# A change to a kernel

A Trainium2 kernel in raw Bass for eight cores. Each change is traced through the code before it is run; then its result is given, and at the end why.

## The inputs

From the reference program:

~~~python
D_MODEL = 1024
BATCH = 16
SEQ = 256
DEPTH = 1
DEC_BATCH = 2
DEC_SEQ = 1024
PAST_LEN = 256
GRID_W = 64
HEAD_DIM = 64
H_A = 8
H_B = 8
KV_B = 2
G_B = H_B // KV_B
W_A = H_A * HEAD_DIM
W_B = H_B * HEAD_DIM
KV_W_B = KV_B * HEAD_DIM
MIX_WIDTH = W_A + W_B
IN_WIDTH = 3 * W_A + W_B + 2 * KV_W_B
NA_ROWS = 8
NA_COLS = 16
SWA_WINDOW = 128
BLOCK = 128
D_FF = 2816
ROPE_THETA = 10000.0
EPS = 1e-6
NEG_INF = -1e30
def setup_inputs(seed: int = 0) -> dict:
    key = jax.random.key(seed)
    ks = jax.random.split(key, 24)
    nrm = lambda k, shape, s: jax.random.normal(k, shape, jnp.float32) * s
    gain = lambda k, shape: 1.0 + 0.01 * jax.random.normal(k, shape, jnp.float32)
    return {
        'x_prompt': nrm(ks[0], (BATCH, SEQ, D_MODEL), 1.0),
        'x_sample': nrm(ks[1], (DEC_BATCH, DEC_SEQ, D_MODEL), 1.0),
        'cache_a_k': nrm(ks[2], (DEC_BATCH, DEPTH, PAST_LEN, H_A, HEAD_DIM), 1.0),
        'cache_a_v': nrm(ks[3], (DEC_BATCH, DEPTH, PAST_LEN, H_A, HEAD_DIM), 1.0),
        'cache_b_k': nrm(ks[4], (DEC_BATCH, DEPTH, PAST_LEN, KV_B, HEAD_DIM), 1.0),
        'cache_b_v': nrm(ks[5], (DEC_BATCH, DEPTH, PAST_LEN, KV_B, HEAD_DIM), 1.0),
        'c': nrm(ks[6], (DEC_BATCH, D_MODEL), 1.0),
        'c_ctx': nrm(ks[7], (D_MODEL,), 1.0),
        'w_mod': nrm(ks[8], (DEPTH, D_MODEL, 6 * D_MODEL), 0.5 * D_MODEL ** -0.5),
        'b_mod': nrm(ks[9], (DEPTH, 6 * D_MODEL), 0.01),
        'g_mix_pre': gain(ks[10], (DEPTH, D_MODEL)),
        'g_mix_post': gain(ks[11], (DEPTH, D_MODEL)),
        'g_ffn_pre': gain(ks[12], (DEPTH, D_MODEL)),
        'g_ffn_post': gain(ks[13], (DEPTH, D_MODEL)),
        'w_in': nrm(ks[14], (DEPTH, D_MODEL, IN_WIDTH), D_MODEL ** -0.5),
        'rpb_a': nrm(ks[15], (DEPTH, H_A, 2 * NA_ROWS - 1, 2 * NA_COLS - 1), 0.1),
        'sink_b': nrm(ks[16], (DEPTH, KV_B, G_B), 0.5),
        'g_grp_a': gain(ks[17], (DEPTH, W_A)),
        'g_grp_b': gain(ks[18], (DEPTH, W_B)),
        'w_out': nrm(ks[19], (DEPTH, MIX_WIDTH, D_MODEL), MIX_WIDTH ** -0.5),
        'w_up': nrm(ks[20], (DEPTH, D_MODEL, 2 * D_FF), D_MODEL ** -0.5),
        'conv_w': nrm(ks[21], (DEPTH, 3, 2 * D_FF), 3 ** -0.5),
        'conv_b': nrm(ks[22], (DEPTH, 2 * D_FF), 0.01),
        'w_down': nrm(ks[23], (DEPTH, D_FF, D_MODEL), D_FF ** -0.5),
    }
~~~

## The kernel

This version passes the check below. Parts that the changes do not touch are left out, as marked.

~~~python
import numpy as np
import concourse.bass as bass
import concourse.mybir as mybir
from concourse.bass_utils import run_bass_kernel_spmd
F32 = mybir.dt.float32
BF16 = mybir.dt.bfloat16
AF = mybir.ActivationFunctionType
ALU = mybir.AluOpType
EPS = 1e-6
NEG = -30000.0
D = 1024
NW = 768
NO = 258
NKB = 514
DFF = 2816
NPAIR = 22
NWU = 14
NH2 = 772
HBW = 1161
SWW = 774
IN_SPECS = [
    ("xp", [512, D]), ("xw", [NW, D]), ("xh", [2, D]),
# ... lines 23 to 29 left out
OUT_SPECS = [
# ... lines 31 to 34 left out
class Sem:
    def __init__(self, nc, name, plan):
        self.h = nc.alloc_semaphore(name)
        self.name = name
        self.plan = plan
        self.n = 0
    def tick(self, key, n=1):
        self.n += n
        self.plan[(self.name, key)] = self.n
        return n
    def at(self, key):
        return self.plan[(self.name, key)] if self.plan["full"] else self.plan.get((self.name, key), 1)
class Eng:
    def __init__(self, e):
        self.e = e
        self.seen = {}
    def wait_ge(self, sem, key):
        v = sem.at(key)
        if self.seen.get(sem.name, 0) < v:
            self.e.wait_ge(sem.h, v)
            self.seen[sem.name] = v
class Arena:
    def __init__(self, nc, lo, hi):
        self.nc, self.pos, self.hi = nc, lo, hi
    def take(self, name, shape, dtype, align=32):
        size = int(np.prod(shape[1:])) * mybir.dt.size(dtype)
        t = self.nc.alloc_sbuf_tensor_at(name, list(shape), dtype, offset=self.pos)
        self.pos += (size + align - 1) // align * align
        assert self.pos <= self.hi, (name, self.pos, self.hi)
        return t
def h2col(t):
    return 128 * t + t // 2 + (1 if t >= 4 else 0)
PAIRS_O = [4, 5, 6, 7, 0, 1, 2, 3]
UNITS_O = [(i, part) for i in PAIRS_O for part in (("c0", "c1", "b1", "b2") if i >= 4 else ("c0", "c1", "u1", "u2", "u3"))]
NUP = 16
def oa_segs(part):
    return {
        "c0": (258, [("C", 0, 0, 258, 0)]),
        "c1": (258, [("C", 1, 0, 258, 0)]),
        "u1": (452, [("W", 0, 0, 129, 0), ("W", 1, 0, 257, 129), ("W", 5, 193, 258, 386), ("W", 5, 0, 1, 451)]),
        "u2": (451, [("W", 2, 0, 258, 0), ("W", 4, 65, 258, 258)]),
        "u3": (258, [("W", 3, 0, 258, 0)]),
        "b1": (388, [("B", 0, 0, 129, 0), ("B", 1, 0, 257, 129), ("X", 0, 0, 258, 386)]),
        "b2": (386, [("B", 2, 1, 258, 0), ("B", 3, 129, 258, 257)]),
    }[part]
def unit_of(u):
    return (u // 8, u % 8, None) if u < NUP else (2,) + UNITS_O[u - NUP]
def first_of_pair(u):
    return u < NUP or unit_of(u)[2] == "c0"
def last_of_pair(u):
    return u < NUP or unit_of(u)[2] in ("b2", "u3")
def pair_no(u):
    return u if u < NUP else NUP + PAIRS_O.index(unit_of(u)[1])
def group_no(n):
    return n // 4
def attn(lo, hi):
    out, late = [], []
    for u in range(lo, hi + 2):
        st = []
        if u < hi:
            st.append(("qk", u))
        if u - 2 >= lo:
            st.append(("pv", u - 2))
            if last_of_pair(u - 2):
                n = pair_no(u - 2)
                st.append(("fin", n))
                if n % 4 == 3:
                    late.append((len(out) + 1, ("gn", n // 4)))
        st += [x for k, x in late if k == len(out)]
        out.append(st)
    out.append([x for k, x in late if k == len(out)])
    return out
def norm(i):
    return [("nq", i), ("nr", i), ("nx", i)]
def schedule():
    s = norm(0) + [("nq", 1), ("nr", 1), ("nx", 1), ("tp", 0)] + norm(2) + [("tp", 1)] + norm(3) + [("tp", 2), ("tp", 3)]
    s += [("cm", 2), ("cm", 3), ("cm", 0), ("cm", 1), ("mod", 0, 0)]
    s += [("kv", t) for t in range(4)] + [("K", t) for t in range(4)]
    for c in range(4):
        s += [("qa", c), ("KT", c)]
    s += [("V", t) for t in range(4)]
    s += [("qb", 0), ("nq", 4), ("nq", 5), ("qb", 1), ("nr", 4), ("nr", 5), ("nx", 4), ("qb", 2), ("nx", 5), ("nq", 6), ("nq", 7), ("tp", 4), ("qb", 3)]
    rows_in = [[("tp", 5), ("nr", 6), ("nr", 7), ("nx", 6), ("nq", 8), ("nq", 9)], [("tp", 6), ("nx", 7), ("nr", 8), ("mod", 1, 0)],
               [("tp", 7), ("nx", 8), ("nr", 9)], [("tp", 8), ("nx", 9)], [("tp", 9), ("mod", 1, 1)]]
    wp = [("kaW", c, 0) for c in range(4)] + [("kaW", c, 1) for c in range(4)] + [("qbO", c) for c in range(4)]
    wp += [("kbW", 0), ("kbW", 1), ("vbW",), ("vx",)] + [("qaO", c) for c in range(4)] + [("vaW", t) for t in range(6)] + [("gt", 4), ("gt", 5)]
    pa = attn(0, NUP)
    done = 0
    for k, st in enumerate(pa):
        s += st
        if k < len(rows_in):
            s += rows_in[k]
        if k >= 2:
            upto = (k - 1) * len(wp) // (len(pa) - 2)
            s += wp[done:upto]
            done = upto
    more = {}
    for y in range(4):
        k = 6 + 8 * y
        for d, x in ((0, [("wo", y, 0)]), (4, [("wo", y, 1), ("cm", 6 + y)]), (6, [("rs", y)]), (7, [("res", y), ("nq", 10 + y)]), (9, [("nr", 10 + y)]),
                     (10, [("nx", 10 + y)]), (12, [("t2", y)])):
            more.setdefault(k + d, []).extend(x)
    oa = attn(NUP, NUP + len(UNITS_O))
    for k, st in enumerate(oa):
        s += st + more.pop(k, [])
    s += [("gt", 10), ("gt", 11)]
    for k in sorted(more):
        s += more[k]
    s += [("m2P",)]
    s += [("wo", 6, 0), ("wo", 6, 1), ("wo", 4, 0), ("res", 6), ("wo", 4, 1)] + norm(14) + [("wo", 5, 0), ("res", 4), ("wo", 5, 1)] + norm(15)
    s += [("up", 0), ("res", 5), ("t2", 6), ("up", 1)] + norm(16) + [("t2", 4), ("up", 2), ("t2", 5)]
    return s
SCHED = schedule()
UP_PP = [3, 0, 1, 2]
def bank_table():
    banks, before, owner = {}, {}, {}
    tn = pn = sn = an = 0
    for st in SCHED:
# ... lines 153 to 157 left out
        elif k == "KT" or k == "tp" and st[1] < 4:
            b = (2 + tn % 2,)
            tn += 1
        elif k in ("K", "kv", "qa", "V", "qb"):
            b = (4 + pn % 4,)
            pn += 1
        elif k in ("qk", "gn"):
# ... lines 165 to 187 left out
        before[st] = prev
    return banks, before, owner
BANKS, BEFORE, LAST_OWNER = bank_table()
def evict_table():
    ev, n = {}, 0
    for st in SCHED:
# ... lines 194 to 197 left out
        elif k in ("qaO", "kaW", "vbW", "vx", "vaW"):
# ... lines 199 to 203 left out
EV = evict_table()
ROPES = [st for st in SCHED if st[0] in ("qbO", "kbW")]
Y_OF_NORM = {10: 0, 11: 1, 12: 2, 13: 3, 14: 6, 15: 4, 16: 5}
NORM_OF_Y = {y: i for i, y in Y_OF_NORM.items()}
def emit(nc, plan):
    di = {n: nc.dram_tensor(n, list(sh), F32, kind="ExternalInput") for n, sh in IN_SPECS}
    do = {n: nc.dram_tensor(n, list(sh), F32, kind="ExternalOutput") for n, sh in OUT_SPECS}
    gscr = nc.dram_tensor("gscr", [2, 2, 2, 512], F32, kind="Internal")
    pp = [nc.alloc_psum_tensor("pp%d" % i, [128, 1024], F32) for i in range(4)]
    ps = [pp[i // 2].ap()[:, 512 * (i % 2):512 * (i % 2) + 512] for i in range(8)]
    psb = [pp[i // 2].ap().bitcast(BF16)[:, 1024 * (i % 2):1024 * (i % 2) + 1024] for i in range(8)]
    pe, act, dve, pool, sp = Eng(nc.tensor), Eng(nc.scalar), Eng(nc.vector), Eng(nc.gpsimd), Eng(nc.sync)
    def sem(name):
        return Sem(nc, name, plan)
    pe_tp, pe_cm, pe_pj, pe_qk, pe_pv, pe_gn, pe_wo, pe_up, pe_down = (
        sem("pe_" + x) for x in ("tp", "cm", "pj", "qk", "pv", "gn", "wo", "up", "down"))
    act_norm, act_ev, act_attn, act_y, act_ffn = (sem("act_" + x) for x in ("norm", "ev", "attn", "y", "ffn"))
    dve_norm, dve_ev, dve_attn, dve_y, dve_ffn = (sem("dve_" + x) for x in ("norm", "ev", "attn", "y", "ffn"))
    pool_cast, pool_rope, pool_sq, pool_gate, pool_a = (sem("pool_" + x) for x in ("cast", "rope", "sq", "gate", "a"))
    l_id, l_cst, l_rope, l_ckv, l_swm, l_wo, l_wd, l_xh = (sem("l_" + x) for x in ("id", "cst", "rope", "ckv", "swm", "wo", "wd", "xh"))
    l_xp = [sem("l_xp%d" % i) for i in range(4)]
    l_xw = [sem("l_xw%d" % i) for i in range(6)]
# ... lines 226 to 231 left out
    s_k, s_kv, s_v = sem("s_k"), sem("s_kv"), sem("s_v")
# ... lines 233 to 242 left out
    AB = keep.take("AB", [128, 2, 2, 16], F32)
    smN = keep.take("smN", [128, 4, 4], F32)
    smY = keep.take("smY", [128, 4, 4], F32)
    xP = keep.take("xP", [128, 4, D], F32)
    xO = keep.take("xO", [128, 2, D], F32)
    xH = keep.take("xH", [2, D], F32)
# ... lines 249 to 260 left out
    wo = wo_.take("wo", [128, 8, D], BF16)
# ... lines 262 to 266 left out
    QT_O = q.take("QT_O", [128, 8, NO], BF16)
    KT_W = q.take("KT_W", [128, 4, NW], BF16)
    KB_W = q.take("KB_W", [128, NKB], BF16, 64)
    V_W = q.take("V_W", [128, 6, 512], BF16)
    V_B = q.take("V_B", [128, 512], BF16)
    V_X = q.take("V_X", [128, 128], BF16)
    KT_C = q.take("KT_C", [128, 5, 256], BF16)
    V_C = q.take("V_C", [128, 2, 640], BF16)
# ... lines 275 to 277 left out
    PT = [a.take("PT%d" % i, [128, 2, 512], BF16) for i in range(4)]
    k_lo = a.pos
    OT = [a.take("OT%d" % i, [128, 4, NO], F32) for i in range(2)]
    g_ = Arena(nc, k_lo, a.pos)
    graw = g_.take("graw", [2, 2, 512], F32)
    ytmp2 = Arena(nc, k_lo + 4 * NO * 4, a.pos).take("ytmp2", [2, D], F32)
# ... lines 284 to 288 left out
    sq = a.take("sq", [128, 4, NO], BF16, 64)
# ... lines 290 to 293 left out
    ytmp = [a.take("ytmp%d" % i, [128, D], F32) for i in range(2)]
    yjunk = [a.take("yjunk%d" % i, [128, 512], BF16) for i in range(2)]
    xn_lo = a.pos
    xn = [a.take("xn%d" % i, [128, D], BF16) for i in range(2)]
# ... lines 298 to 305 left out
    stg_kv = kv_.take("stg_kv", [128, 4, 256], F32)
# ... lines 307 to 315 left out
    QT_P = p_.take("QT_P", [128, 8, 512], BF16)
    KT_P = p_.take("KT_P", [128, 5, 512], BF16)
    V_P = p_.take("V_P", [128, 4, 640], BF16)
# ... lines 319 to 323 left out
    HB = [hb_.take("HB%d" % i, [128, 2, HBW], BF16) for i in range(2)]
# ... lines 325 to 327 left out
    h2T = h2_.take("h2T", [128, 8, NH2], BF16)
    sw_ = Arena(nc, tail + 9344 + 12352, END)
    SWM = sw_.take("SWM", [128, SWW], BF16)
# ... lines 331 to 343 left out
    gcol = cst[:, 206:238].rearrange("p (w n) -> p w n", w=2)
    bcol = cst[:, 238:302].rearrange("p (w a n) -> p w a n", w=2, a=2)
    def on_act(i):
        return i < 4 or i < 10 and i % 2 == 0 or i > 14
    def norm_rows(i):
        if i < 4:
            return xP[:, i, :], 128
        if i < 10:
            t = i - 4
            return (xO[:, t - 2, :] if t in (2, 3) else xws[t if t < 2 else t - 2][:]), 128
        return y_rows(Y_OF_NORM[i])[0:2]
    def y_rows(y):
        if y < 4:
            return xP[:, y, :], 128, 0
        if y < 6:
            return xO[:, y - 4, :], 128, 1
        return xH[0:2, :], 2, 1
    wup_v = di["w_up"].ap()
    MOD_SLOT = {2: 0, 3: 1, 0: 2, 1: 3}
    def mod_slot(jc):
        return MOD_SLOT[jc] if jc < 4 else jc % 2
    def tensor_program():
        def bank_free(st):
            for p in BEFORE.get(st, []):
# ... lines 368 to 386 left out
                elif EV[p] == "act":
                    pe.wait_ge(act_ev, p)
                else:
                    pe.wait_ge(dve_ev, p)
        def transposes(st, i):
            p = norm_rows(i)[1]
            pe.wait_ge(l_id, "all")
            pe.wait_ge(dve_norm, ("xn", i))
            for kc in range(8):
                b, o = (BANKS[st][0], kc) if len(BANKS[st]) == 1 else (BANKS[st][kc % 2], kc // 2)
                ins = pe.e.transpose(out=psb[b][:, o * 128:o * 128 + p], in_=xn[i % 2][0:p, kc * 128:(kc + 1) * 128], identity=identb[0:p, 0:p])
            ins.then_inc(pe_tp.h, pe_tp.tick(st))
        def contract(pb, lhsT, rhs, first=None):
            for kc in range(8):
                if first is not None:
                    pe.wait_ge(first[kc], (first[8], kc))
                ins = pe.e.matmul(pb, lhsT=lhsT(kc), rhs=rhs(kc), start=(kc == 0), stop=(kc == 7))
            return ins
# ... lines 405 to 444 left out
        def condition(st):
            jc = st[1]
            pe.wait_ge(act_norm, "sT")
            pe.wait_ge(l_wm[mod_slot(jc)], jc)
            for ct in range(4):
                o = (jc % 2) * 8 + ct * 2
                for kc in range(8):
                    ins = pe.e.matmul(ps[BANKS[st][0]][:, o:o + 2], lhsT=wm[mod_slot(jc)][:, kc, ct * 128:(ct + 1) * 128], rhs=sT[:, kc, :],
                                      start=(kc == 0), stop=(kc == 7))
            ins.then_inc(pe_cm.h, pe_cm.tick(st))
        def gate(st):
            jc = st[1]
            pe.wait_ge(l_wm[mod_slot(jc)], jc)
            for kc in range(8):
                ins = pe.e.matmul(ps[BANKS[st][0]][0:2, :], lhsT=sT[:, kc, :], rhs=wm[mod_slot(jc)][:, kc, :], start=(kc == 0), stop=(kc == 7))
            ins.then_inc(pe_cm.h, pe_cm.tick(st))
        def scores(st):
# ... lines 462 to 465 left out
            if s < 2:
                if u == 0:
                    for t in range(4):
                        pe.wait_ge(act_ev if EV[("KT", t)] == "act" else dve_ev, ("KT", t))
                        pe.wait_ge(act_ev if EV[("qb", t)] == "act" else dve_ev, ("qb", t))
                for k2 in range(2):
                    for p in range(2):
                        lo = 64 * p
                        ins = pe.e.matmul(ps[b[p]][:, k2 * 256:(k2 + 1) * 256], lhsT=KT_P[lo:lo + 64, kc, s * 256 + k2 * 128:s * 256 + (k2 + 1) * 128],
                                          rhs=QT_P[lo:lo + 64, i, s * 256:(s + 1) * 256], start=True, stop=True)
                ins.then_inc(pe_qk.h, pe_qk.tick(u))
                return
            width, runs = oa_segs(part)
# ... lines 479 to 556 left out
        def up_part(u, lo, hi):
            g, gv = u // 2, u % 2
            pu = pp[UP_PP[u % 4]]
            for kc in range(8):
                ins = pe.e.matmul(pu[:, lo:hi], lhsT=wu[g % NWU][:, kc, gv, :], rhs=h2T[:, kc, lo:hi], start=(kc == 0), stop=(kc == 7))
            return ins
        for st in SCHED:
# ... lines 564 to 630 left out
    def y_banks(y):
        if y < 7:
            return [ps[BANKS[("wo", y, hf)][0]] for hf in range(2)]
        b = 2 * UP_PP[(y - 7) % 4]
        return [ps[b], ps[b + 1]]
# ... lines 636 to 665 left out
        if k == "vbW":
            return plain(V_B[:], pb[:, :])
        return plain(V_X[0:2, :], pb[0:2, 0:128])
    def h2_cols(y, kc):
        st = ("t2", y)
        src = psb[BANKS[st][kc % 2]][:, kc // 2 * 128:kc // 2 * 128 + (2 if y == 6 else 128)]
        return h2T[:, kc, 514:NH2:257] if y == 6 else h2T[:, kc, h2col(y):h2col(y) + 128], src
    def scalar_program():
        def scaled(o, i):
            return act.e.activation(out=o, in_=i, func=AF.Copy, scale=0.125)
        def plain(o, i):
            return act.e.activation(out=o, in_=i, func=AF.Copy)
        def norm_squares(i):
            rows_, p = norm_rows(i)
            sm = smN[0:p, i % 4, :]
            if i < 4:
                act.wait_ge(l_xp[i], "in")
            elif i < 10:
                act.wait_ge(l_xw[i - 4], "in")
            else:
                act.wait_ge(dve_y, ("x", Y_OF_NORM[i], 1))
            if i >= 4:
                act.wait_ge(dve_norm, ("xn", i - 4))
            act.e.activation(out=(junk_a if i < 10 else junk)[0:p, :], in_=rows_, func=AF.Square, accum_out=sm[:, 0:1]).then_inc(act_norm.h, act_norm.tick(("ssq", i)))
        def norm_root(i):
            p = norm_rows(i)[1]
            sm = smN[0:p, i % 4, :]
            act.wait_ge(dve_norm, "eps")
            act.wait_ge(act_norm if on_act(i) else dve_norm, ("ssq", i))
            if not on_act(i):
                act.wait_ge(dve_norm, ("xn", i - 4))
            act.e.activation(out=sm[:, 1:2], in_=sm[:, 0:1], func=AF.Ln, scale=1.0 / D, bias=epsb[0:p, 0:1]).then_inc(act_norm.h, act_norm.tick(("ln", i)))
            act.wait_ge(act_norm, ("ln", i))
            act.e.activation(out=sm[:, 1:2], in_=sm[:, 1:2], func=AF.Exp, scale=-0.5).then_inc(act_norm.h, act_norm.tick(("rstd", i)))
        def post_squares(y, hf, pe_sem, junk_):
            p = 2 if y == 6 else 128
            act.wait_ge(pe_sem, (y, hf))
            act.wait_ge(dve_y, ("x", PRIOR[y], 1))
            act.e.activation(out=junk_[hf][0:p, :], in_=y_banks(y)[hf][0:p, :], func=AF.Square,
                             accum_out=smY[0:p, y % 4, hf:hf + 1]).then_inc(act_y.h, act_y.tick(("ysq", y, hf)))
        def post_rstd(y):
            sm = smY[0:2 if y == 6 else 128, y % 4, :]
            act.wait_ge(dve_y, ("half", y))
            if y < 4:
                act.wait_ge(dve_y, ("ysq", y, 1))
            else:
                act.wait_ge(act_y, ("ysq", y, 1))
            act.e.activation(out=sm[:, 3:4], in_=sm[:, 1:2], func=AF.Ln, scale=1.0 / D, bias=sm[:, 2:3]).then_inc(act_y.h, act_y.tick(("yln", y)))
            act.wait_ge(act_y, ("yln", y))
            act.e.activation(out=sm[:, 3:4], in_=sm[:, 3:4], func=AF.Exp, scale=-0.5).then_inc(act_y.h, act_y.tick(("yrs", y)))
        act.wait_ge(l_cst, "all")
        act.e.activation(out=sT[:], in_=condT, func=AF.Silu).then_inc(act_norm.h, act_norm.tick("sT"))
        act.e.activation(out=esT[:], in_=sinkT, func=AF.Exp).then_inc(act_norm.h, act_norm.tick("es"))
        for st in SCHED:
            k = st[0]
# ... lines 721 to 737 left out
            elif k == "fin":
# ... lines 739 to 747 left out
                R = Rb[n % 2][:, 0:w]
# ... lines 749 to 768 left out
            elif k == "wo":
                if st[1] >= 4:
                    post_squares(st[1], st[2], pe_wo, yjunk)
                    if st[2] == 1:
                        post_rstd(st[1])
            elif k == "gt" and st[1] >= 10:
                act.wait_ge(pe_cm, st)
                act.e.activation(out=graw[:, st[1] % 2, :], in_=ps[BANKS[st][0]][0:2, :], func=AF.Copy).then_inc(act_norm.h, act_norm.tick(st))
            elif k == "t2" and st[1] >= 4:
                y = st[1]
                act.wait_ge(pe_tp, st)
                act.wait_ge(dve_norm, "AB1")
                for kc in range(1, 8, 2):
# ... lines 782 to 798 left out
    PRIOR = {4: 0, 5: 1, 6: 2, 7: 3, 8: 4, 9: 5, 10: 6, 11: 7, 12: 8}
    assert all(y - PRIOR[y] == 4 for y in PRIOR)
    def vector_program():
        def scaled(o, i):
            return dve.e.tensor_scalar_mul(out=o, in0=i, scalar1=0.125)
        def plain(o, i):
            return dve.e.tensor_copy(out=o, in_=i)
        def norm_squares(i):
            rows_, p = norm_rows(i)
            if i >= 10:
                dve.wait_ge(pool_rope, "end")
                dve.wait_ge(dve_y, ("x", Y_OF_NORM[i], 1))
            else:
                dve.wait_ge(l_xw[i - 4], "in")
            dve.wait_ge(act_norm, ("rstd", i - 4))
            dve.e.scalar_tensor_tensor(out=junk[0:p, :], in0=rows_, scalar=1.0, in1=rows_, op0=ALU.mult, op1=ALU.mult,
                                       accum_out=smN[0:p, i % 4, 0:1]).then_inc(dve_norm.h, dve_norm.tick(("ssq", i)))
        def norm_scale(i):
            rows_, p = norm_rows(i)
            dve.wait_ge(act_norm, ("rstd", i))
            if i >= 2:
                dve.wait_ge(pe_tp, ("tp", i - 2) if i - 2 < 10 else ("t2", Y_OF_NORM[i - 2]))
            dve.e.tensor_scalar_mul(out=xn[i % 2][0:p, :], in0=rows_, scalar1=smN[0:p, i % 4, 1:2]).then_inc(dve_norm.h, dve_norm.tick(("xn", i)))
        def modulate(dst, w, kc, rr):
            return dve.e.tensor_scalar(out=dst, in0=dst, scalar1=AB[:, w, 0, 2 * kc + rr:2 * kc + rr + 1],
                                       scalar2=AB[:, w, 1, 2 * kc + rr:2 * kc + rr + 1], op0=ALU.mult, op1=ALU.add)
        def scales(w):
            dve.wait_ge(dve_norm, ("cm", 6 * w + 3))
            dve.e.scalar_tensor_tensor(out=AB[:, w, 0, :], in0=AB[:, w, 0, :], scalar=1.0, in1=gcol[:, w, :],
                                       op0=ALU.add, op1=ALU.mult).then_inc(dve_norm.h, dve_norm.tick("AB%d" % w))
        def post_gate(y, hf, yt):
            p, rr = (y_rows(y) if y < 7 else y_rows(y - 7))[1:3]
            which, sl = 0 if y < 7 else 1, slice(hf * 512, (hf + 1) * 512)
            sm, bank = smY[0:p, y % 4, :], y_banks(y)[hf][0:p, :]
            half = lambda: dve.e.tensor_scalar(out=sm[:, 2:3], in0=sm[:, 0:1], scalar1=1.0 / D, scalar2=EPS, op0=ALU.mult,
                                               op1=ALU.add).then_inc(dve_y.h, dve_y.tick(("half", y)))
            if y < 4:
                dve.wait_ge(l_gate[0], "all")
                dve.wait_ge(pe_wo, (y, hf))
                dve.e.tensor_copy(out=yt[0:p, sl], in_=bank).then_inc(dve_y.h, dve_y.tick(("yfree", y, hf)))
                dve.wait_ge(dve_y, ("yfree", y, hf))
                dve.e.scalar_tensor_tensor(out=yjunk[hf][0:p, :], in0=yt[0:p, sl], scalar=1.0, in1=yt[0:p, sl], op0=ALU.mult, op1=ALU.mult,
                                           accum_out=sm[:, hf:hf + 1]).then_inc(dve_y.h, dve_y.tick(("ysq", y, hf)))
                dve.wait_ge(dve_y, ("ysq", y, hf))
                if hf == 0:
                    half()
                dve.e.tensor_tensor(out=yt[0:p, sl], in0=yt[0:p, sl], in1=Gbc[0:p, rr, sl], op=ALU.mult).then_inc(dve_y.h, dve_y.tick(("yst", y) if hf else ("yst0", y)))
                return
            dve.wait_ge(act_y, ("ysq", y, hf))
            if hf == 0:
                half()
            dve.wait_ge(l_gate[which], "all")
            dve.e.tensor_tensor(out=yt[0:p, sl], in0=bank, in1=Gbc[0:p, rr, sl], op=ALU.mult).then_inc(dve_y.h, dve_y.tick(("yst", y) if hf else ("yst0", y)))
            plan[("dve_y", ("yfree", y, hf))] = dve_y.n
        def post_add(y, yt):
            rows_, p = y_rows(y if y < 7 else y - 7)[0:2]
            if y == 6:
                dve.wait_ge(l_xh, "in")
            dve.wait_ge(act_y, ("yrs", y))
            dve.wait_ge(dve_y, ("yst", y))
            for h in range(2):
                sl = slice(h * 512, (h + 1) * 512)
                dve.e.scalar_tensor_tensor(out=rows_[:, sl], in0=yt[0:p, sl], scalar=smY[0:p, y % 4, 3:4], in1=rows_[:, sl],
                                           op0=ALU.mult, op1=ALU.add).then_inc(dve_y.h, dve_y.tick(("x", y, h)))
        dve.e.memset(ones64[:], 1.0)
        dve.e.memset(onesb[:], 1.0)
        dve.e.memset(V_X[:], 0.0)
        dve.e.memset(epsb[:], EPS).then_inc(dve_norm.h, dve_norm.tick("eps"))
        for st in SCHED:
            k = st[0]
            if k == "nq":
                if not on_act(st[1]):
                    norm_squares(st[1])
            elif k == "nx":
                norm_scale(st[1])
            elif EV.get(st) == "dve":
                if k == "vx":
                    dve.wait_ge(dve_norm, "eps")
                evict(dve, st, scaled, plain).then_inc(dve_ev.h, dve_ev.tick(st))
            elif k == "cm":
                jc = st[1]
# ... lines 880 to 955 left out
            elif k == "wo":
                post_gate(st[1], st[2], ytmp2 if st[1] == 6 else ytmp[st[1] % 2])
            elif k == "res":
                post_add(st[1], ytmp2 if st[1] == 6 else ytmp[st[1] % 2])
            elif k == "m2P":
                dve.wait_ge(dve_norm, "AB1")
                dve.wait_ge(dve_norm, ("cm", 7))
                for t in range(4):
                    dve.wait_ge(act_ev if EV[("t2", t)] == "act" else dve_ev, ("t2", t))
                dve.e.memset(h2T[:, :, 256:514:257], 0.0)
                for kc in range(8):
                    ins = modulate(h2T[:, kc, 0:514].rearrange("p (s n) -> p s n", s=2)[:, :, 0:256], 1, kc, 0)
                ins.then_inc(dve_norm.h, dve_norm.tick("h2P"))
            elif k == "t2" and st[1] >= 4:
                y = st[1]
                dve.wait_ge(pe_tp, st)
                for kc in range(0, 8, 2):
                    dst, src = h2_cols(y, kc)
# ... lines 974 to 995 left out
    def gpsimd_program():
        def rows_4k(t, n):
            return t[:].rearrange("p (k j) n -> p k (j n)", j=n)
        def load_mod(jc):
            slot = mod_slot(jc)
            pool.e.dma_start(out=rows_4k(wm[slot], 2), in_=di["w_mod"].ap()[jc].rearrange("k p n -> p k n")).then_inc(l_wm[slot].h, l_wm[slot].tick(jc, 16))
        def load_w(k, src):
            pool.e.dma_start(out=rows_4k(w_s[k], 4 if k == "kv" else 2), in_=src.rearrange("k p n -> p k n")).then_inc(l_w[k].h, l_w[k].tick("all", 16))
        def load_hb(i):
            pool.e.dma_start(out=HB[i % 2][:].rearrange("p h n -> p (h n)"), in_=di["nabias"].ap()[i]).then_inc(l_hb[i % 2].h, l_hb[i % 2].tick(i, 16))
        def load_up(g):
            pool.e.dma_start(out=wu[g % NWU][:].rearrange("p k v n -> p (k v n)"), in_=wup_v[g]).then_inc(l_wu[g % NWU].h, l_wu[g % NWU].tick(g, 16))
        def load_down(k):
            pool.e.dma_start(out=wd[:, 2 * k:2 * k + 2, :].rearrange("p g n -> p (g n)"), in_=di["w_down"].ap()[k]).then_inc(l_wd.h, l_wd.tick("all", 16))
        pool.e.dma_start(out=identb[:], in_=di["ident"].ap()).then_inc(l_id.h, l_id.tick("all", 16))
        for jc in (2, 3, 0, 1):
# ... lines 1012 to 1017 left out
        for t in range(6):
            pool.e.dma_start(out=xO[:, t - 2, :] if t in (2, 3) else xws[t if t < 2 else t - 2][:],
                             in_=di["xw"].ap()[t * 128:(t + 1) * 128, :]).then_inc(l_xw[t].h, l_xw[t].tick("in", 16))
        nwu = 0
        for st in SCHED:
            k = st[0]
            if k in ("K", "kv", "V"):
# ... lines 1025 to 1031 left out
                else:
                    pool.e.tensor_copy(out=V_P[:, t, 512:640], in_=src[:, 128:256])
                    ins = pool.e.tensor_copy(out=kbf[t][:, 512:640], in_=src[:, 0:128])
                ins.then_inc(pool_cast.h, pool_cast.tick(st))
            elif st == ("tp", 9):
                pool.wait_ge(pe_tp, ("tp", 8))
                load_mod(4)
                load_mod(5)
                pool.e.dma_start(out=KT_C[:].rearrange("p c n -> p (c n)"), in_=di["ckt"].ap().rearrange("p c n -> p (c n)")).then_inc(l_ckv.h, l_ckv.tick("k", 16))
                pool.e.dma_start(out=V_C[:].rearrange("p c n -> p (c n)"), in_=di["cv"].ap().rearrange("p c n -> p (c n)")).then_inc(l_ckv.h, l_ckv.tick("all", 16))
            elif st == ("qaO", 3):
                pool.wait_ge(pe_pj, st)
                pool.e.dma_start(out=wo[:], in_=di["w_out"].ap().rearrange("c p n -> p c n")).then_inc(l_wo.h, l_wo.tick("all", 16))
                pool.wait_ge(pe_pj, ("KT", 3))
                pool.e.dma_start(out=SWM[:], in_=di["swmask"].ap()).then_inc(l_swm.h, l_swm.tick("all", 16))
            elif k == "gt" and st[1] < 6 or k == "cm" and st[1] >= 6:
                pool.wait_ge(pe_cm, st)
                load_mod(st[1] + 2)
            elif k in ("qbO", "kbW"):
# ... lines 1051 to 1061 left out
            elif k == "fin":
# ... lines 1063 to 1067 left out
                o_ = OT[n // 4 % 2][:, n % 4, 0:w]
                pool.e.tensor_tensor(out=sq[:, n % 4, 0:w], in0=o_, in1=o_, op=ALU.mult).then_inc(pool_sq.h, pool_sq.tick(n))
                if n == NUP - 1:
                    pool.wait_ge(pe_pv, NUP - 1)
                    load_hb(0)
                    load_hb(1)
                if n >= NUP + 2:
                    pool.wait_ge(pe_pj, LAST_PROJ)
                    for _ in range(2):
                        if nwu < 10:
                            load_up(nwu)
                            nwu += 1
                if n >= NUP + 4 and n < NUP + 6:
                    i = n - NUP - 4
                    pool.wait_ge(pe_qk, NUP + UNITS_O.index((i, "u3")))
                    load_hb(i + 2)
            elif k == "gt" and st[1] >= 10:
                hf = st[1] % 2
                pool.wait_ge(l_bg[1], "all")
                pool.wait_ge(act_norm, st)
                pool.e.tensor_tensor(out=graw[:, hf, :], in0=graw[:, hf, :], in1=bg[1][:, hf, 0, :], op=ALU.add).then_inc(pool_gate.h, pool_gate.tick(("sum", st[1])))
                pool.wait_ge(pool_gate, ("sum", st[1]))
                pool.e.tensor_tensor(out=bg[1][:, hf, 0, :], in0=graw[:, hf, :], in1=bg[1][:, hf, 1, :], op=ALU.mult).then_inc(pool_gate.h, pool_gate.tick(("gate", st[1])))
            elif st == ("wo", 5, 1):
                while nwu < 10:
                    load_up(nwu)
                    nwu += 1
# ... lines 1095 to 1106 left out
    LAST_PROJ = [st for st in SCHED if st[0] in ("qaO", "kaW", "qbO", "kbW", "vbW", "vx", "vaW")][-1]
    def sync_program():
        def load_x(dst, src, sem_):
            sp.e.dma_start(out=dst, in_=src).then_inc(sem_.h, sem_.tick("in", 16))
        sp.e.dma_start(out=cst[:], in_=di["cst"].ap()).then_inc(l_cst.h, l_cst.tick("all", 16))
        for t in range(4):
            load_x(xP[:, t, :], di["xp"].ap()[t * 128:(t + 1) * 128, :], l_xp[t])
        sp.e.dma_start(out=bg[0][:].rearrange("r h b n -> r (h b n)"), in_=di["gateb"].ap()[0]).then_inc(l_bg[0].h, l_bg[0].tick("all", 16))
        load_x(xH[:], di["xh"].ap(), l_xh)
        for st in SCHED:
            k = st[0]
            if k in ("K", "kv", "V"):
                ts = slice(st[1] * 128, (st[1] + 1) * 128)
                sp.wait_ge(act_ev if EV[st] == "act" else dve_ev, st)
                if k == "kv":
                    sp.e.dma_start(out=do["nbk"].ap()[ts, :], in_=stg_kv[:, st[1], 0:128]).then_inc(s_kv.h, s_kv.tick((st, "k"), 16))
                    sp.e.dma_start(out=do["nbv"].ap()[ts, :], in_=stg_kv[:, st[1], 128:256]).then_inc(s_kv.h, s_kv.tick("all", 16))
                elif k == "K":
                    sp.e.dma_start(out=do["nak"].ap()[ts, :], in_=stg_k[:, st[1], :]).then_inc(s_k.h, s_k.tick("all", 16))
                else:
                    sp.e.dma_start(out=do["nav"].ap()[ts, :], in_=stg_v[:, st[1], :]).then_inc(s_v.h, s_v.tick("all", 16))
            elif st == ("mod", 1, 1):
                sp.wait_ge(pe_tp, ("tp", 9))
                sp.wait_ge(dve_norm, ("ssq", 9))
                sp.e.dma_start(out=rope_q[:].rearrange("p t n -> p (t n)"), in_=di["ropeq"].ap()).then_inc(l_rope.h, l_rope.tick("q", 16))
                sp.e.dma_start(out=rope_k[:].rearrange("p t n -> p (t n)"), in_=di["ropek"].ap()).then_inc(l_rope.h, l_rope.tick("all", 16))
            elif k == "gt":
                w = st[1] // 6
# ... lines 1135 to 1158 left out
def build_program():
    plan = {"full": False}
    emit(bass.Bass("TRN2", target_bir_lowering=False), plan)
    plan["full"] = True
    nc = bass.Bass("TRN2", target_bir_lowering=False)
    emit(nc, plan)
    return nc
def _window(j):
    if j in (1, 2):
        rows = [4 * j - 4 + k for k in range(12)]
    elif j == 0:
        rows = [4, 5, 6, 7, 0, 1, 2, 3, 4, 5, 6, 7]
    else:
        rows = [8, 9, 10, 11, 12, 13, 14, 15, 8, 9, 10, 11]
    win = np.concatenate([64 * r + np.arange(64) for r in rows])
    if j >= 2:
        win[752:768] = 64 * (4 * j - 5) + np.arange(48, 64)
    return win
# ... lines 1177 to 1213 left out
def _rope(pos):
    inv = (1.0 / (10000.0 ** (np.arange(16, dtype=np.float32) / 16))).astype(np.float32)
    cos = np.zeros((64, len(pos)), np.float32)
    sin = np.zeros((64, len(pos)), np.float32)
    for d in range(64):
        ang = ((pos // 64 if d < 32 else pos % 64).astype(np.float32) * inv[d % 16]).astype(np.float32)
        cos[d] = np.cos(ang)
        sin[d] = np.sin(ang) * (-1.0 if d % 32 < 16 else 1.0)
    return np.stack([np.concatenate([cos, cos], 0), np.concatenate([sin, sin], 0)], 1)
_CACHE = {}
def kernel(x_prompt, x_sample, cache_a_k, cache_a_v, cache_b_k, cache_b_v, c, c_ctx,
# ... lines 1225 to 1260 left out
    for core in range(8):
        b, j = core // 4, core % 4
        xs = x_sample[b]
        halo = np.zeros((2, D), np.float32)
# ... lines 1265 to 1277 left out
        cv = np.concatenate([f(np.asarray(cache_a_v)[b, 0]).reshape(256, 512), f(np.asarray(cache_b_v)[b, 0]).reshape(256, 128)], 1)
# ... lines 1279 to 1290 left out
    res = run_bass_kernel_spmd(nc, in_maps, core_ids=list(range(8)))
    R = res.results
# ... lines 1293 to 1296 left out
    nbk = np.concatenate([R[i]["nbk"].reshape(2, 1, 256, 2, 64) for i in range(8)], 0)
    nbv = np.concatenate([R[i]["nbv"].reshape(2, 1, 256, 2, 64) for i in range(8)], 0)
# ... lines 1299 to 1301 left out
~~~

## The check

Each version is built for the chip and then run in the instruction-level simulator with its race detector on. The run must end, and the outputs must be finite and agree with the reference within bounds. A version can fail by a data race, a semaphore race, a deadlock, NaN or inf, wrong values, a read of memory that it has not written, or a refusal by the build. The simulator fills memory that was never written with NaN and refuses most reads of bytes that still belong to an earlier tile.

## Change 1, to the kernel above

~~~diff
--- before.py
+++ after.py
@@ -113,36 +113,36 @@
     for c in range(4):
         s += [("qa", c), ("KT", c)]
     s += [("V", t) for t in range(4)]
-    s += [("qb", 0), ("nq", 4), ("nq", 5), ("qb", 1), ("nr", 4), ("nr", 5), ("nx", 4), ("qb", 2), ("nx", 5), ("nq", 6), ("nq", 7), ("tp", 4), ("qb", 3)]
-    rows_in = [[("tp", 5), ("nr", 6), ("nr", 7), ("nx", 6), ("nq", 8), ("nq", 9)], [("tp", 6), ("nx", 7), ("nr", 8), ("mod", 1, 0)],
-               [("tp", 7), ("nx", 8), ("nr", 9)], [("tp", 8), ("nx", 9)], [("tp", 9), ("mod", 1, 1)]]
-    wp = [("kaW", c, 0) for c in range(4)] + [("kaW", c, 1) for c in range(4)] + [("qbO", c) for c in range(4)]
-    wp += [("kbW", 0), ("kbW", 1), ("vbW",), ("vx",)] + [("qaO", c) for c in range(4)] + [("vaW", t) for t in range(6)] + [("gt", 4), ("gt", 5)]
+    more = {k: [("qb", k)] for k in range(4)}
+    for j in range(6):
+        for d, x in ((1, ("nq", 4 + j)), (2, ("nr", 4 + j)), (3, ("nx", 4 + j)), (4, ("tp", 4 + j))):
+            more.setdefault(j + d, []).insert(0, x)
+    more[6].append(("mod", 1, 0))
+    more[9].append(("mod", 1, 1))
+    wp = [("kaW", c, 0) for c in range(4)] + [("gt", 4)] + [("kaW", c, 1) for c in range(4)] + [("gt", 5)] + [("qaO", c) for c in range(4)]
+    wp += [("qbO", c) for c in range(4)] + [("kbW", 0), ("kbW", 1), ("vbW",), ("cm", 6), ("vx",)]
+    wp += [("vaW", t) for t in range(3)] + [("cm", 7)] + [("vaW", t) for t in range(3, 6)]
     pa = attn(0, NUP)
     done = 0
     for k, st in enumerate(pa):
-        s += st
-        if k < len(rows_in):
-            s += rows_in[k]
-        if k >= 2:
-            upto = (k - 1) * len(wp) // (len(pa) - 2)
+        s += st + more.get(k, [])
+        if k >= 7:
+            upto = (k - 6) * len(wp) // (len(pa) - 7)
             s += wp[done:upto]
             done = upto
-    more = {}
+    more = {2: [("cm", 8)], 9: [("cm", 9)]}
     for y in range(4):
-        k = 6 + 8 * y
-        for d, x in ((0, [("wo", y, 0)]), (4, [("wo", y, 1), ("cm", 6 + y)]), (6, [("rs", y)]), (7, [("res", y), ("nq", 10 + y)]), (9, [("nr", 10 + y)]),
-                     (10, [("nx", 10 + y)]), (12, [("t2", y)])):
+        k = 4 + 8 * y
+        for d, x in ((0, [("wo", y, 0)]), (4, [("wo", y, 1)]), (6, [("rs", y)]), (7, [("res", y), ("nq", 10 + y)]), (9, [("nr", 10 + y)]),
+                     (10, [("nx", 10 + y)]), (12, [("t2", y)] + ([("m2P", 0)] if y == 1 else []))):
             more.setdefault(k + d, []).extend(x)
     oa = attn(NUP, NUP + len(UNITS_O))
-    for k, st in enumerate(oa):
+    for k, st in enumerate(oa[:-1]):
         s += st + more.pop(k, [])
-    s += [("gt", 10), ("gt", 11)]
-    for k in sorted(more):
-        s += more[k]
-    s += [("m2P",)]
-    s += [("wo", 6, 0), ("wo", 6, 1), ("wo", 4, 0), ("res", 6), ("wo", 4, 1)] + norm(14) + [("wo", 5, 0), ("res", 4), ("wo", 5, 1)] + norm(15)
-    s += [("up", 0), ("res", 5), ("t2", 6), ("up", 1)] + norm(16) + [("t2", 4), ("up", 2), ("t2", 5)]
+    assert sorted(more) == [len(oa) - 1, len(oa) + 1], more
+    s += more[len(oa) - 1] + [("gt", 10)] + more[len(oa) + 1] + [("gt", 11)] + oa[-1] + [("m2P", 1)]
+    s += [("wo", 6, 0), ("wo", 6, 1), ("wo", 4, 0), ("wo", 4, 1), ("rs", 6), ("res", 6), ("wo", 5, 0), ("rs", 4), ("res", 4), ("nq", 14), ("wo", 5, 1)]
+    s += [("nr", 14), ("nx", 14), ("nq", 15), ("rs", 5), ("nr", 15), ("nx", 15), ("up", 0), ("res", 5), ("t2", 6), ("nq", 16), ("nr", 16), ("nx", 16), ("up", 1), ("t2", 4), ("up", 2), ("t2", 5)]
     return s
 SCHED = schedule()
 UP_PP = [3, 0, 1, 2]
@@ -158,7 +158,7 @@
         elif k == "KT" or k == "tp" and st[1] < 4:
             b = (2 + tn % 2,)
             tn += 1
-        elif k in ("K", "kv", "qa", "V", "qb"):
+        elif k in ("K", "kv", "qa", "V"):
             b = (4 + pn % 4,)
             pn += 1
         elif k in ("qk", "gn"):
@@ -219,7 +219,7 @@
         sem("pe_" + x) for x in ("tp", "cm", "pj", "qk", "pv", "gn", "wo", "up", "down"))
     act_norm, act_ev, act_attn, act_y, act_ffn = (sem("act_" + x) for x in ("norm", "ev", "attn", "y", "ffn"))
     dve_norm, dve_ev, dve_attn, dve_y, dve_ffn = (sem("dve_" + x) for x in ("norm", "ev", "attn", "y", "ffn"))
-    pool_cast, pool_rope, pool_sq, pool_gate, pool_a = (sem("pool_" + x) for x in ("cast", "rope", "sq", "gate", "a"))
+    pool_cast, pool_rope, pool_sq, pool_gate, pool_halo, pool_a = (sem("pool_" + x) for x in ("cast", "rope", "sq", "gate", "halo", "a"))
     l_id, l_cst, l_rope, l_ckv, l_swm, l_wo, l_wd, l_xh = (sem("l_" + x) for x in ("id", "cst", "rope", "ckv", "swm", "wo", "wd", "xh"))
     l_xp = [sem("l_xp%d" % i) for i in range(4)]
     l_xw = [sem("l_xw%d" % i) for i in range(6)]
@@ -344,7 +344,7 @@
     gcol = cst[:, 206:238].rearrange("p (w n) -> p w n", w=2)
     bcol = cst[:, 238:302].rearrange("p (w a n) -> p w a n", w=2, a=2)
     def on_act(i):
-        return i < 4 or i < 10 and i % 2 == 0 or i > 14
+        return i < 4 or i < 10 and i % 2 == 0 or i > 13
     def norm_rows(i):
         if i < 4:
             return xP[:, i, :], 128
@@ -391,7 +391,10 @@
         def transposes(st, i):
             p = norm_rows(i)[1]
             pe.wait_ge(l_id, "all")
-            pe.wait_ge(dve_norm, ("xn", i))
+            if i == 14:
+                pe.wait_ge(pool_halo, "xn")
+            else:
+                pe.wait_ge(dve_norm, ("xn", i))
             for kc in range(8):
                 b, o = (BANKS[st][0], kc) if len(BANKS[st]) == 1 else (BANKS[st][kc % 2], kc // 2)
                 ins = pe.e.transpose(out=psb[b][:, o * 128:o * 128 + p], in_=xn[i % 2][0:p, kc * 128:(kc + 1) * 128], identity=identb[0:p, 0:p])
@@ -467,7 +470,8 @@
                 if u == 0:
                     for t in range(4):
                         pe.wait_ge(act_ev if EV[("KT", t)] == "act" else dve_ev, ("KT", t))
-                        pe.wait_ge(act_ev if EV[("qb", t)] == "act" else dve_ev, ("qb", t))
+                if 4 <= u < 8:
+                    pe.wait_ge(act_ev if EV[("qb", i - 4)] == "act" else dve_ev, ("qb", i - 4))
                 for k2 in range(2):
                     for p in range(2):
                         lo = 64 * p
@@ -666,6 +670,11 @@
         if k == "vbW":
             return plain(V_B[:], pb[:, :])
         return plain(V_X[0:2, :], pb[0:2, 0:128])
+    def x_there(eng, y):
+        if y == 6:
+            eng.wait_ge(pool_halo, "x")
+        else:
+            eng.wait_ge(dve_y, ("x", y, 1))
     def h2_cols(y, kc):
         st = ("t2", y)
         src = psb[BANKS[st][kc % 2]][:, kc // 2 * 128:kc // 2 * 128 + (2 if y == 6 else 128)]
@@ -683,7 +692,7 @@
             elif i < 10:
                 act.wait_ge(l_xw[i - 4], "in")
             else:
-                act.wait_ge(dve_y, ("x", Y_OF_NORM[i], 1))
+                x_there(act, Y_OF_NORM[i])
             if i >= 4:
                 act.wait_ge(dve_norm, ("xn", i - 4))
             act.e.activation(out=(junk_a if i < 10 else junk)[0:p, :], in_=rows_, func=AF.Square, accum_out=sm[:, 0:1]).then_inc(act_norm.h, act_norm.tick(("ssq", i)))
@@ -700,7 +709,9 @@
         def post_squares(y, hf, pe_sem, junk_):
             p = 2 if y == 6 else 128
             act.wait_ge(pe_sem, (y, hf))
-            act.wait_ge(dve_y, ("x", PRIOR[y], 1))
+            x_there(act, PRIOR[y])
+            if y in (4, 5):
+                act.wait_ge(act_y, ("ysq", {4: 6, 5: 4}[y], hf))
             act.e.activation(out=junk_[hf][0:p, :], in_=y_banks(y)[hf][0:p, :], func=AF.Square,
                              accum_out=smY[0:p, y % 4, hf:hf + 1]).then_inc(act_y.h, act_y.tick(("ysq", y, hf)))
         def post_rstd(y):
@@ -713,6 +724,8 @@
             act.e.activation(out=sm[:, 3:4], in_=sm[:, 1:2], func=AF.Ln, scale=1.0 / D, bias=sm[:, 2:3]).then_inc(act_y.h, act_y.tick(("yln", y)))
             act.wait_ge(act_y, ("yln", y))
             act.e.activation(out=sm[:, 3:4], in_=sm[:, 3:4], func=AF.Exp, scale=-0.5).then_inc(act_y.h, act_y.tick(("yrs", y)))
+        for t in (1, 3):
+            act.e.dma_start(out=xP[:, t, :], in_=di["xp"].ap()[t * 128:(t + 1) * 128, :]).then_inc(l_xp[t].h, l_xp[t].tick("in", 16))
         act.wait_ge(l_cst, "all")
         act.e.activation(out=sT[:], in_=condT, func=AF.Silu).then_inc(act_norm.h, act_norm.tick("sT"))
         act.e.activation(out=esT[:], in_=sinkT, func=AF.Exp).then_inc(act_norm.h, act_norm.tick("es"))
@@ -769,8 +782,6 @@
             elif k == "wo":
                 if st[1] >= 4:
                     post_squares(st[1], st[2], pe_wo, yjunk)
-                    if st[2] == 1:
-                        post_rstd(st[1])
             elif k == "gt" and st[1] >= 10:
                 act.wait_ge(pe_cm, st)
                 act.e.activation(out=graw[:, st[1] % 2, :], in_=ps[BANKS[st][0]][0:2, :], func=AF.Copy).then_inc(act_norm.h, act_norm.tick(st))
@@ -852,8 +863,6 @@
             plan[("dve_y", ("yfree", y, hf))] = dve_y.n
         def post_add(y, yt):
             rows_, p = y_rows(y if y < 7 else y - 7)[0:2]
-            if y == 6:
-                dve.wait_ge(l_xh, "in")
             dve.wait_ge(act_y, ("yrs", y))
             dve.wait_ge(dve_y, ("yst", y))
             for h in range(2):
@@ -870,7 +879,8 @@
                 if not on_act(st[1]):
                     norm_squares(st[1])
             elif k == "nx":
-                norm_scale(st[1])
+                if st[1] != 14:
+                    norm_scale(st[1])
             elif EV.get(st) == "dve":
                 if k == "vx":
                     dve.wait_ge(dve_norm, "eps")
@@ -956,15 +966,17 @@
             elif k == "wo":
                 post_gate(st[1], st[2], ytmp2 if st[1] == 6 else ytmp[st[1] % 2])
             elif k == "res":
-                post_add(st[1], ytmp2 if st[1] == 6 else ytmp[st[1] % 2])
+                if st[1] != 6:
+                    post_add(st[1], ytmp[st[1] % 2])
             elif k == "m2P":
+                p = st[1]
                 dve.wait_ge(dve_norm, "AB1")
                 dve.wait_ge(dve_norm, ("cm", 7))
-                for t in range(4):
+                for t in (2 * p, 2 * p + 1):
                     dve.wait_ge(act_ev if EV[("t2", t)] == "act" else dve_ev, ("t2", t))
-                dve.e.memset(h2T[:, :, 256:514:257], 0.0)
+                dve.e.memset(h2T[:, :, 257 * p + 256:257 * p + 257], 0.0)
                 for kc in range(8):
-                    ins = modulate(h2T[:, kc, 0:514].rearrange("p (s n) -> p s n", s=2)[:, :, 0:256], 1, kc, 0)
+                    ins = modulate(h2T[:, kc, 257 * p:257 * p + 256], 1, kc, 0)
                 ins.then_inc(dve_norm.h, dve_norm.tick("h2P"))
             elif k == "t2" and st[1] >= 4:
                 y = st[1]
@@ -1018,6 +1030,11 @@
         for t in range(6):
             pool.e.dma_start(out=xO[:, t - 2, :] if t in (2, 3) else xws[t if t < 2 else t - 2][:],
                              in_=di["xw"].ap()[t * 128:(t + 1) * 128, :]).then_inc(l_xw[t].h, l_xw[t].tick("in", 16))
+        for jc in (4, 5):
+            pool.wait_ge(pe_cm, ("cm", jc - 2))
+            load_mod(jc)
+        pool.e.dma_start(out=KT_C[:].rearrange("p c n -> p (c n)"), in_=di["ckt"].ap().rearrange("p c n -> p (c n)")).then_inc(l_ckv.h, l_ckv.tick("k", 16))
+        pool.e.dma_start(out=V_C[:].rearrange("p c n -> p (c n)"), in_=di["cv"].ap().rearrange("p c n -> p (c n)")).then_inc(l_ckv.h, l_ckv.tick("all", 16))
         nwu = 0
         for st in SCHED:
             k = st[0]
@@ -1033,17 +1050,15 @@
                     pool.e.tensor_copy(out=V_P[:, t, 512:640], in_=src[:, 128:256])
                     ins = pool.e.tensor_copy(out=kbf[t][:, 512:640], in_=src[:, 0:128])
                 ins.then_inc(pool_cast.h, pool_cast.tick(st))
-            elif st == ("tp", 9):
-                pool.wait_ge(pe_tp, ("tp", 8))
-                load_mod(4)
-                load_mod(5)
-                pool.e.dma_start(out=KT_C[:].rearrange("p c n -> p (c n)"), in_=di["ckt"].ap().rearrange("p c n -> p (c n)")).then_inc(l_ckv.h, l_ckv.tick("k", 16))
-                pool.e.dma_start(out=V_C[:].rearrange("p c n -> p (c n)"), in_=di["cv"].ap().rearrange("p c n -> p (c n)")).then_inc(l_ckv.h, l_ckv.tick("all", 16))
             elif st == ("qaO", 3):
                 pool.wait_ge(pe_pj, st)
                 pool.e.dma_start(out=wo[:], in_=di["w_out"].ap().rearrange("c p n -> p c n")).then_inc(l_wo.h, l_wo.tick("all", 16))
+            elif st == ("qk", 0):
                 pool.wait_ge(pe_pj, ("KT", 3))
                 pool.e.dma_start(out=SWM[:], in_=di["swmask"].ap()).then_inc(l_swm.h, l_swm.tick("all", 16))
+            elif k == "qk" and st[1] >= NUP and unit_of(st[1])[1:] in ((0, "u3"), (1, "u3")):
+                pool.wait_ge(pe_qk, st[1])
+                load_hb(unit_of(st[1])[1] + 2)
             elif k == "gt" and st[1] < 6 or k == "cm" and st[1] >= 6:
                 pool.wait_ge(pe_cm, st)
                 load_mod(st[1] + 2)
@@ -1068,19 +1083,14 @@
                 o_ = OT[n // 4 % 2][:, n % 4, 0:w]
                 pool.e.tensor_tensor(out=sq[:, n % 4, 0:w], in0=o_, in1=o_, op=ALU.mult).then_inc(pool_sq.h, pool_sq.tick(n))
                 if n == NUP - 1:
-                    pool.wait_ge(pe_pv, NUP - 1)
+                    pool.wait_ge(pe_qk, NUP - 1)
                     load_hb(0)
                     load_hb(1)
-                if n >= NUP + 2:
+                if n in (NUP + 2, NUP + 3, NUP + 5, NUP + 6, NUP + 7):
                     pool.wait_ge(pe_pj, LAST_PROJ)
                     for _ in range(2):
-                        if nwu < 10:
-                            load_up(nwu)
-                            nwu += 1
-                if n >= NUP + 4 and n < NUP + 6:
-                    i = n - NUP - 4
-                    pool.wait_ge(pe_qk, NUP + UNITS_O.index((i, "u3")))
-                    load_hb(i + 2)
+                        load_up(nwu)
+                        nwu += 1
             elif k == "gt" and st[1] >= 10:
                 hf = st[1] % 2
                 pool.wait_ge(l_bg[1], "all")
@@ -1088,6 +1098,18 @@
                 pool.e.tensor_tensor(out=graw[:, hf, :], in0=graw[:, hf, :], in1=bg[1][:, hf, 0, :], op=ALU.add).then_inc(pool_gate.h, pool_gate.tick(("sum", st[1])))
                 pool.wait_ge(pool_gate, ("sum", st[1]))
                 pool.e.tensor_tensor(out=bg[1][:, hf, 0, :], in0=graw[:, hf, :], in1=bg[1][:, hf, 1, :], op=ALU.mult).then_inc(pool_gate.h, pool_gate.tick(("gate", st[1])))
+            elif st == ("res", 6):
+                pool.wait_ge(l_xh, "in")
+                pool.wait_ge(act_y, ("yrs", 6))
+                pool.wait_ge(dve_y, ("yst", 6))
+                pool.e.tensor_scalar_mul(out=ytmp2[:], in0=ytmp2[:], scalar1=smY[0:2, 2, 3:4]).then_inc(pool_halo.h, pool_halo.tick("t"))
+                pool.wait_ge(pool_halo, "t")
+                pool.e.tensor_tensor(out=xH[:], in0=xH[:], in1=ytmp2[:], op=ALU.add).then_inc(pool_halo.h, pool_halo.tick("x"))
+            elif st == ("nx", 14):
+                pool.wait_ge(pool_halo, "x")
+                pool.wait_ge(act_norm, ("rstd", 14))
+                pool.wait_ge(pe_tp, ("t2", Y_OF_NORM[12]))
+                pool.e.tensor_scalar_mul(out=xn[0][0:2, :], in0=xH[:], scalar1=smN[0:2, 14 % 4, 1:2]).then_inc(pool_halo.h, pool_halo.tick("xn"))
             elif st == ("wo", 5, 1):
                 while nwu < 10:
                     load_up(nwu)
@@ -1109,22 +1131,25 @@
         def load_x(dst, src, sem_):
             sp.e.dma_start(out=dst, in_=src).then_inc(sem_.h, sem_.tick("in", 16))
         sp.e.dma_start(out=cst[:], in_=di["cst"].ap()).then_inc(l_cst.h, l_cst.tick("all", 16))
-        for t in range(4):
+        for t in (0, 2):
             load_x(xP[:, t, :], di["xp"].ap()[t * 128:(t + 1) * 128, :], l_xp[t])
         sp.e.dma_start(out=bg[0][:].rearrange("r h b n -> r (h b n)"), in_=di["gateb"].ap()[0]).then_inc(l_bg[0].h, l_bg[0].tick("all", 16))
         load_x(xH[:], di["xh"].ap(), l_xh)
         for st in SCHED:
             k = st[0]
-            if k in ("K", "kv", "V"):
+            if k in ("K", "V"):
                 ts = slice(st[1] * 128, (st[1] + 1) * 128)
                 sp.wait_ge(act_ev if EV[st] == "act" else dve_ev, st)
-                if k == "kv":
-                    sp.e.dma_start(out=do["nbk"].ap()[ts, :], in_=stg_kv[:, st[1], 0:128]).then_inc(s_kv.h, s_kv.tick((st, "k"), 16))
-                    sp.e.dma_start(out=do["nbv"].ap()[ts, :], in_=stg_kv[:, st[1], 128:256]).then_inc(s_kv.h, s_kv.tick("all", 16))
-                elif k == "K":
+                if k == "K":
                     sp.e.dma_start(out=do["nak"].ap()[ts, :], in_=stg_k[:, st[1], :]).then_inc(s_k.h, s_k.tick("all", 16))
                 else:
                     sp.e.dma_start(out=do["nav"].ap()[ts, :], in_=stg_v[:, st[1], :]).then_inc(s_v.h, s_v.tick("all", 16))
+                if st == ("V", 3):
+                    for t in range(4):
+                        ts = slice(t * 128, (t + 1) * 128)
+                        sp.wait_ge(act_ev if EV[("kv", t)] == "act" else dve_ev, ("kv", t))
+                        sp.e.dma_start(out=do["nbk"].ap()[ts, :], in_=stg_kv[:, t, 0:128]).then_inc(s_kv.h, s_kv.tick(("k", t), 16))
+                        sp.e.dma_start(out=do["nbv"].ap()[ts, :], in_=stg_kv[:, t, 128:256]).then_inc(s_kv.h, s_kv.tick("all", 16))
             elif st == ("mod", 1, 1):
                 sp.wait_ge(pe_tp, ("tp", 9))
                 sp.wait_ge(dve_norm, ("ssq", 9))
~~~

### Trace

1. Hunks in order.
 - `schedule`: norms 4–9, `qb`, `gt`, `cm`, `wo`, `m2P` and the tail are reordered; `rs` is added for y 6, 4, 5.
 - `bank_table`: `qb` leaves the `4 + pn % 4` rotation.
 - New semaphore `pool_halo`; `on_act(14)` becomes true.
 - `transposes`, `x_there`, `post_squares`: the halo waits move to `pool_halo`; yjunk waits are added.
 - `scores`: the `qb` wait becomes per unit.
 - ACT issues the xP 1 and 3 loads; `post_rstd` leaves `wo`.
 - DVE drops `nx` 14 and `res` 6; `m2P` is split.
 - GpSimd: earlier loads of mod 4/5, KT_C, V_C and SWM; moved HB and wu loads; halo arithmetic on `ytmp2`, `xH`, `xn[0]`.
 - SP: xP 0 and 2 only; the `kv` stores follow `("V", 3)`.

2. Does the schedule's assertion hold? `attn(16, 52)` has 38 loop entries plus one, so `len(oa)` = 39. For y=3, k=28 gives keys 28, 32, 34, 35, 37, 38, 40. The loop over `oa[:-1]` pops 0..37, leaving [38, 40]. For pa, 19 entries: k=18 gives 12*34//12 = 34, so all of `wp` is emitted.

3. Do the window projections precede their inputs? Step 6 is nq9, nr8, nx7, tp6, then `("mod", 1, 0)`. At k=7, upto = 2: two `kaW(c,0)`. At k=8, upto = 5: the other two and gt 4. At k=9, upto = 8, after tp9 and `("mod", 1, 1)`: the first `kaW(c,1)`. Each half follows its modulation.

4. Norm chain 4–9: nx6 (step 5) waits tp4 (step 4); nq8 on ACT (step 5) waits xn4 (step 3); nr9 waits xn5 (step 4). No engine waits on a later stage.

5. `qb` inside the prompt attention: `qb` c is placed after step c, and `scores` waits `("qb", i - 4)` for u = 4..7, at steps 4..7. Units 12..15 read chunks 4..7 as well, but PE already made those waits. The bank `qb` now takes falls in a left-out branch, as does `bank_free`; no verdict rests on it.

6. mod 4/5: slots 0 and 1, last read by cm 2 and cm 3. `pool.wait_ge(pe_cm, ("cm", jc - 2))` waits exactly those. PE reaches cm 2 after tp 0–3, which need loads already issued, so there is no cycle. KT_C and V_C lose the tp 8 wait; whether the `q` arena overlays anything still live then is in left-out allocation lines.

7. wo load: it still waits `("qaO", 3)`, but `qbO`, `kbW` and `vbW` now come after that. Does `wo` (16 KiB) overlay the qb or kv weights? The arena's bounds are left out. The printed order `kaW` then `qaO` does finish those two projections before the load. Open, not a finding.

8. SWM waits `("KT", 3)` as before, only sooner. HB: at fin 15 GpSimd waits `pe_qk` 15 in place of `pe_pv` 15. In the same branch the squares of `o_` come first, and pair 15's output comes from its pv, so that product is downstream of PE's pv 15. HB 2 and 3: `unit_of(u)[1:]` gives (0,"u3") and (1,"u3"), the same units the removed lookup named, and the wait is on that same qk. wu: five trips of two make 10, at or later than the old trips, with the `LAST_PROJ` wait kept.

9. `m2P`: p=0 covers columns 0..255 with zero column 256; p=1 covers 257..512 with 513. `h2col` gives 0, 128, 257, 385. p=0 sits at key 24 after t2 1, and cm 9 is at key 9, so AB1 can exist. `"h2P"` ticks twice; the full pass holds the final value, so a wait on it covers both halves.

10. Halo add on GpSimd: it waits `l_xh`, yrs 6 and yst 6; the multiply uses `smY[0:2, 2, 3:4]`, and 6 % 4 = 2. The add waits `"t"`. All operands are SBUF and start at partition 0; the Trainium skill forbids GpSimd PSUM, which neither instruction touches.

11. `nx` 14: xn[0] was last read by t2 of norm 12, y=2, and `pe.wait_ge`'s counterpart `pool.wait_ge(pe_tp, ("t2", Y_OF_NORM[12]))` covers it. PE then waits `pool_halo` `"xn"`. The next writer, norm 16 on DVE, waits `("t2", 6)`. smN slot 2 is guarded by xn 10 on ACT.

12. Norm 14 on ACT writes `junk`, which DVE wrote for norm 13. `norm_root(13)` on ACT waited dve `("ssq", 13)` earlier. nr14 waits ssq 14 before nq15, and nr15 before nq16. No unordered pair.

13. With `post_rstd` out of `wo`, does yjunk[hf] race on ACT? y=4 waits ysq(6,hf) and y=5 waits ysq(4,hf). For y=6, DVE's y=3 write is covered by `post_rstd(3)`, which waits dve `("ysq", 3, 1)`. y=10 reuses smY slot 2; `x_there` waits `pool_halo` `"x"`, which follows GpSimd's read. The `rs` branch of `scalar_program` is left out; it already served y 0..3.

14. Tail for deadlock. ACT: squares 6, squares 4, rs 6, square (5,0), rs 4, nq14, square (5,1), nr14, nq15, rs 5. DVE: gates 6, 4, (5,0), res 4, gate (5,1), nx15, res 5. res 4 needs yrs 4, issued after square (5,0), which needs PE only; gate (5,0) needs that square. nq15 needs x(4), from res 4. nq14 needs GpSimd's x, which needs yrs 6. nx16 needs t2 6, which needs GpSimd's xn. No cycle.

15. gt 10 now precedes the last gn. `graw` sits in OT[0], group 4's tile; group 4's gn is at index 18. PE's gn waits for the squares before gt 10, and ACT has seen DVE's ssq 13 from step 37. `ytmp2` lies in OT[1]; its write waits squares of wo 6, which follow gn 5. mod 10 is loaded after cm 8, slot 0.

16. xP 1 and 3 move to ACT's queue with the same semaphore and count. The `kv` stores change order only; `"all"` stays the last of eight. Any waiter on the renamed `"k"` keys would be in left-out lines.

17. Every printed dependency closes. The riskiest new access is GpSimd's write of `xn[0]`, closed by the `("t2", Y_OF_NORM[12])` wait; the remaining doubt is overlays under `wo` and KT_C, and the `qb` bank, which if wrong would show as a data race. The forecast is a pass.

Verdict before the run: it passes the check (chance of passing: 66 in 100).

### Result

The version passed the check. It also gave the right result on a Trainium2 chip.

## Why change 1 passed

A near version failed with a data race:

~~~text
RaceCondition: Single-core race (core 0)
WRITE(yjunk0_109) without proper synchronization with prior op WRITE(yjunk0_109) which is Activation instruction #188, but this WRITE is only synchronized with Activation instructions through #187.
Prior Instruction I-3446 : ACT Activation out=[dt.bfloat16@yjunk0_109_set:[[512, 2], [1, 512]], dt.float32@smY_52_set+8:[[16, 2], [1, 1]]] in=[dt.float32@pp3_set:[[1024, 2], [1, 512]], 0, 1, 0] func=ActivationFunctionType.Square  update:S[act_y]++1
[cut]
~~~

From that version to this one:

~~~diff
--- before.py
+++ after.py
@@ -711,4 +711,6 @@
             act.wait_ge(pe_sem, (y, hf))
             x_there(act, PRIOR[y])
+            if y in (4, 5):
+                act.wait_ge(act_y, ("ysq", {4: 6, 5: 4}[y], hf))
             act.e.activation(out=junk_[hf][0:p, :], in_=y_banks(y)[hf][0:p, :], func=AF.Square,
                              accum_out=smY[0:p, y % 4, hf:hf + 1]).then_inc(act_y.h, act_y.tick(("ysq", y, hf)))
~~~

`schedule` now puts `("wo", 4, 0), ("wo", 4, 1)` before `("rs", 6)`, and `post_rstd` has left the `wo` branch. In the earlier kernel `post_rstd(6)` ran there and did `act.wait_ge(act_y, ("ysq", y, 1))` before the square of y = 4, so both `yjunk` halves were settled. Now Activation squares y = 6 and y = 4 into the same `junk_[hf]` back to back. `x_there(act, PRIOR[y])` looks at y = 0, not at y = 6.

The added `act.wait_ge(act_y, ("ysq", {4: 6, 5: 4}[y], hf))` replaces the lost wait. The near version lacks only that. Its message names the prior write: two partitions, `yjunk0`, `smY` offset 8, which is slot 2, column 0, so the y = 6, hf = 0 square. The later write is cut; likely it is (4, 0). It was "only synchronized with Activation instructions through #187".

The rule comes from the message: a second Activation write of the same bytes needs a wait or an explicit drain that orders it after the first, and issue order does not count. For y = 5 the wait is likely redundant: if the left-out `rs` branch calls `post_rstd(6)`, `("yln", 6)` is a later `act_y` count than both squares of y = 4. This split is not run.

The trace in hindsight. The forecast was right. Step 13 decided it: it saw that `post_rstd` had left `wo` and closed the repeated `yjunk` writes with the new waits.

Step 2 is false in "12*34//12 = 34": `wp` has 14 + 9 + 7 = 30 items, so the last trip gives 30.

Step 3 is false in "At k=9, upto = 8": 3*30//12 = 7. Only two `kaW(c, 1)` follow there, and the order it concluded still holds.

The pass settles the doubts of steps 5, 6 and 7 on the `qb` bank and on what lies under KT_C and `wo`. Step 14 is too strong in "which needs PE only": the square (5, 0) also waits for `("x", 1, 1)` through `x_there(act, PRIOR[y])` and for `("ysq", 4, 0)`. Both come earlier in the schedule, so its finding of no cycle still holds.

Steps 8, 13, 15 and 16 rest partly on left-out lines.

To carry over. When a reordering moves a block with a wait out from between two Activation instructions that write the same scratch tile, check that another semaphore wait still orders the second write after the first.
